# A change to a kernel

A Trainium2 kernel in raw Bass. Each change is traced through the code before it is run; then its result is given, and at the end why.

## The inputs

From the reference program:

~~~python
D_MODEL = 1024
BATCH = 1
SEQ = 512
DEPTH = 1
GLA_HEADS = 4
GLA_QK = D_MODEL // 2
GLA_V = D_MODEL
GLA_DK = GLA_QK // GLA_HEADS
GLA_DV = GLA_V // GLA_HEADS
GLA_LOWRANK = 16
GLA_LOGIT_NORM = 16.0
HGRN_EXPAND = 128
HGRN_HEADS = D_MODEL // HGRN_EXPAND
HGRN_K = D_MODEL
HGRN_V = D_MODEL
HGRN_DV = HGRN_V // HGRN_HEADS
D_FF = ((8 * D_MODEL // 3 + 255) // 256) * 256
CONV_W = 3
CHUNK = 64
EPS = 1e-6
IN_SIZES = (GLA_QK, GLA_QK, GLA_V, GLA_V, GLA_LOWRANK,
            HGRN_K, HGRN_K, HGRN_V, HGRN_V, D_MODEL, D_MODEL)
D_IN = sum(IN_SIZES)
kernel_name = "hybrid_gla_hgrn2_convffn_adaln"
_drawn_inputs = setup_inputs
def setup_inputs(seed: int = 0) -> dict:
    key = jax.random.key(seed)
    ks = jax.random.split(key, 20)
    def nrm(k, shape, scale):
        return jax.random.normal(k, shape, jnp.float32) * scale
    return {
        "x": nrm(ks[0], (BATCH, SEQ, D_MODEL), 1.0),
        "c": nrm(ks[1], (BATCH, D_MODEL), 1.0),
        "w_ada": nrm(ks[2], (DEPTH, D_MODEL, 6 * D_MODEL), 0.5 * D_MODEL ** -0.5),
        "b_ada": nrm(ks[3], (DEPTH, 6 * D_MODEL), 0.02),
        "norm_mix_w": 1.0 + nrm(ks[4], (DEPTH, D_MODEL), 0.02),
        "w_in": nrm(ks[5], (DEPTH, D_MODEL, D_IN), D_MODEL ** -0.5),
        "w_gk2": nrm(ks[6], (DEPTH, GLA_LOWRANK, GLA_QK), GLA_LOWRANK ** -0.5),
        "b_gk2": nrm(ks[7], (DEPTH, GLA_QK), 0.1),
        "gla_norm_w": 1.0 + nrm(ks[8], (DEPTH, GLA_DV), 0.02),
        "hgrn_lb": nrm(ks[9], (DEPTH + 1, HGRN_K), 0.1),
        "hgrn_norm_w": 1.0 + nrm(ks[10], (DEPTH, HGRN_DV), 0.02),
        "w_out": nrm(ks[11], (DEPTH, D_MODEL, D_MODEL), D_MODEL ** -0.5),
        "norm_ffn_w": 1.0 + nrm(ks[12], (DEPTH, D_MODEL), 0.02),
        "w_up": nrm(ks[13], (DEPTH, D_MODEL, 2 * D_FF), D_MODEL ** -0.5),
        "conv_w": nrm(ks[14], (DEPTH, CONV_W, 2 * D_FF), CONV_W ** -0.5),
        "conv_b": nrm(ks[15], (DEPTH, 2 * D_FF), 0.02),
        "w_down": nrm(ks[16], (DEPTH, D_FF, D_MODEL), D_FF ** -0.5),
        "final_norm_w": 1.0 + nrm(ks[17], (D_MODEL,), 0.02),
    }
def setup_inputs(seed=0):
    import zlib
    import numpy as np
    out = dict(_drawn_inputs(seed))
    spreads = {}
    factors = {'b_ada': 2.736,
     'norm_mix_w': 8.0,
     'w_gk2': 2.728,
     'b_gk2': 8.0,
     'gla_norm_w': 27.145,
     'hgrn_lb': 8.0,
     'hgrn_norm_w': 22.985,
     'norm_ffn_w': 22.748,
     'conv_b': 21.99,
     'final_norm_w': 8.503}
    for name, (base, spread) in spreads.items():
        noise = np.random.default_rng([zlib.crc32(name.encode()), seed]).standard_normal(out[name].shape)
        drawn = base * np.exp(spread * noise) if base else spread * noise
        out[name] = __import__('jax').numpy.asarray(drawn.astype(out[name].dtype))
    for name, factor in factors.items():
        out[name] = (out[name] * factor).astype(out[name].dtype)
    return out
~~~

## The kernel

This version passes the check below. Parts that the changes do not touch are left out, as marked.

~~~python
from contextlib import ExitStack
import concourse.bass as bass
from concourse import mybir
F32 = mybir.dt.float32
F32R = mybir.dt.float32r
BF16 = mybir.dt.bfloat16
U32 = mybir.dt.uint32
ALU = mybir.AluOpType
ACT = mybir.ActivationFunctionType
P = 128
D = 1024
T = 512
KT = D // P
# ... lines 14 to 16 left out
GROUPS = 4
# ... lines 18 to 22 left out
LOGIT_NORM = 16.0
# ... lines 24 to 34 left out
S_A, S_HQ, S_B = 8, 12, 14
RING, RAW = 6, 3
AHEAD = 4
PIECES = KT // 2
# ... lines 39 to 55 stand in the diff
EXEC = [(g, n) for g in range(GROUPS) for n in RUNS[g]]
SPLIT_AT = ({1: ((0, 6),), 6: ((0, 7), (1, 2)), 7: ((0, 12), (1, 3)), 12: ((0, 13), (1, 4)), 13: ((1, 0), (1, 1))},
            {0: ((1, 5),), 1: ((1, 6),), 2: ((1, 7),), 6: ((2, 2),), 7: ((1, 12), (2, 3)), 12: ((1, 13), (2, 4)),
             13: ((2, 0), (2, 1))},
# ... lines 60 to 63 left out
SPLITS = [(0, 0), (0, 1)] + [m for g in range(GROUPS) for n in RUNS[g] for m in SPLIT_AT[g].get(n, ())]
FIRST = PIECES + NG
# ... lines 66 to 68 left out
assert U_OUT % RING == 0 and sorted(SPLITS[:-2]) == sorted(EXEC)
# ... lines 70 to 92 left out
P11, PT1, PT2, P22, PT3, P21, PT4 = range(7)
WU = (NP + 1) // 2
# ... lines 95 to 145 left out
def slot_free(g, n):
    u = exec_of(g, n) if g < GROUPS else U_OUT
    if g < GROUPS and quad_of(n) is not None:
# ... lines 149 to 154 left out
    return PIECES + max(j for j in range(NG) if g_slot(j) == w_slot(g, n)) + 1
def act_count(g, n):
    i = EXEC.index((g, n))
    return TT + sum(not S_HQ <= m < S_B for _, m in EXEC[:i + 1])
def dve_count(g, n):
    i = EXEC.index((g, n))
    return sum(m >= S_A for _, m in EXEC[:i + 1])
def g_end(q, p):
    return 2 * G_PASSES.index((q, p)) + 1
# ... lines 164 to 175 stand in the diff
assert len(ADA_AT) == GROUPS * KT
def ada_rows_at(g, n):
    return [r for r, at in enumerate(ADA_AT) if at == (g, n)]
def build(nc, x, c, w_ada, b_ada, norm_mix_w, w_in, w_gk2, b_gk2, gla_norm_w, hgrn_lb, hgrn_norm_w,
          w_out, norm_ffn_w, w_up, conv_w, conv_b, w_down, final_norm_w, out):
    ctx = ExitStack()
    with ctx:
        def sem(name):
            return ctx.enter_context(nc.semaphore(name))
        def sbuf(stack):
            def alloc(name, shape, dt=F32):
                return stack.enter_context(nc.sbuf_tensor(name, shape, dt))
# ... lines 188 to 190 left out
        w_hi = sb("w_hi", [P, RING, KT, P], F32R)
        w_lo = sb("w_lo", [P, RING, KT, P], F32R)
# ... lines 193 to 196 left out
        ident = sb("ident", [P, P])
# ... lines 198 to 238 left out
        sg = sm("sg", [P, 2, T])
# ... lines 240 to 258 left out
        stack = sm("stack", [P, 32])
# ... lines 260 to 266 left out
        g_gate = sg_("g_gate", [P, 2 * TT, 2 * P])
# ... lines 268 to 291 left out
        load_in = [sem(f"load_in{i}") for i in range(TT + PIECES)]
# ... lines 293 to 297 left out
        ada0_in = [sem(f"ada0_in{i}") for i in range(PIECES)]
# ... lines 299 to 320 left out
        lr_done = sem("lr_done")
# ... lines 322 to 326 left out
        stack_made = sem("stack_made")
        ada_folded = sem("ada_folded")
        ada_summed = sem("ada_summed")
        h_full_made = sem("h_full_made")
        h_hi_made = sem("h_hi_made")
        h_lo_made = sem("h_lo_made")
        hi_made = sem("hi_made")
        lo_made = sem("lo_made")
        proj_done = sem("proj_done")
# ... lines 336 to 340 left out
        a_made = sem("a_made")
        t_made = sem("t_made")
        stashed = sem("stashed")
        folded = sem("folded")
        side_sig = sem("side_sig")
        side_weighed = sem("side_weighed")
# ... lines 347 to 370 left out
        sides_made = sem("sides_made")
        gated = sem("gated")
# ... lines 373 to 404 left out
        t_added = [sem(f"t_added{i}") for i in range(WU)]
# ... lines 406 to 444 left out
        def g_dest(x):
            q, p, b = G_TILES[x]
            kind, g = QUADS[2 * q + (p in (GS4, GS3))]
            t = b + 2 * (p in (GS3, GA22))
            return kind, (side_a if kind == "A" else side_b)(g, t)
        def block_at(q, k, i):
            at = G_PLACES[q][k]
            if at == 0:
                return raw[:, i].rearrange("p k c -> p (k c)").rearrange("p (a b) -> p a b", b=T)
            if at == 1:
                return (raw[:, 2] if i == 0 else g_blocks[:, 0].rearrange("p a b -> p (a b)").rearrange("p (k c) -> p k c", c=P)
                        ).rearrange("p k c -> p (k c)").rearrange("p (a b) -> p a b", b=T)
            if at == 2:
                return g_blocks[:, 1 + i]
            return g_blocks[:, 3] if i == 0 else g_block4[:]
        def block_count(q, k, i):
            at = G_PLACES[q][k]
            s_ = 2 * at + i
            return load_in[s_], (16 if s_ < TT else 32) + 32 * (q + 1)
# ... lines 464 to 468 left out
        def flat(ap):
            return ap.rearrange("p a b -> p (a b)")
        def wide_w(ring, j):
            return ring[:, g_slot(j)].rearrange("p k c -> p (k c)")
        def left_full(a):
            k0, t0 = ((0, T // 2), (0, 0), (4, 0), (4, T // 2))[a]
            return h_full[:, k0:k0 + 4, t0:t0 + T // 2]
# ... lines 476 to 520 left out
        def _(sp):
# ... lines 522 to 539 left out
            def load(u, src, free):
                if free is not None:
                    sp.wait_ge(lo_made, free)
                sp.dma_start(raw[:, raw_slot(u)], src).then_inc(raw_in[raw_slot(u)], 16)
            def block_load(q, k, i):
                if q:
                    done = {0: GA22, 1: GS3, 2: GS4, 3: G21}[G_PLACES[q - 1].index(G_PLACES[q][k])]
                    sp.wait_ge(lo_made, PIECES + g_end(q - 1, done) + i)
                for half in range(2):
                    sp.dma_start(block_at(q, k, i)[:, :, half * 2 * P:(half + 1) * 2 * P], block_src(q, k, i, half)
                                 ).then_inc(block_count(q, k, i)[0], 16)
            def block_free(place):
                done = {0: GA22, 1: GS3, 2: GS4, 3: G21}[G_PLACES[PAIRS - 1].index(place)]
                return PIECES + g_end(PAIRS - 1, done) + 1
# ... lines 554 to 558 left out
            def ada_load(r):
                if r >= GROUPS * KT:
# ... lines 561 to 563 left out
                else:
                    sp.wait_ge(side_sig, NT)
                    sp.wait_ge(side_weighed, NT)
                sp.dma_start(ada_w[:, r % 2], wada_v[:, r % KT, (2 + r // KT) * D:(3 + r // KT) * D]
# ... lines 568 to 589 stand in the diff
                unit_load(g, n)
            ada_load(0)
            ada_load(1)
            def group_loads(g):
                for n in RUNS[g]:
                    for m in SPLIT_AT[g].get(n, ()):
# ... lines 596 to 598 left out
                        elif u < U_OUT + 2:
# ... lines 600 to 608 left out
            for j in range(KT):
                if j >= 2:
                    out_load(j)
                if j == 2:
                    sp.wait_ge(o_done, 3 * GROUPS)
                    sp.wait_ge(rn_made, 2 * GROUPS)
# ... lines 615 to 636 left out
            for i in range(WU):
                u = U_DOWN + i
                sp.wait_ge(lo_made, u - RAW + 1)
                sp.dma_start(wide(raw[:, raw_slot(u)], i), down_rows(0, i, left)).then_inc(raw_in[raw_slot(u)], 16)
            for i in (3, 4, 5, 0, 1, 2):
                if i >= 3:
                    sp.wait_ge(prod_made, FT)
                else:
                    sp.wait_ge(lo_made, U_DOWN + WU)
                sp.dma_start(t_three(i), down_rows(1, i, right)).then_inc(r22_in, 16)
            for i in range(WU):
                sp.wait_ge(lo_made, U_DOWN + place(PT3, i) + 1)
# ... lines 649 to 660 left out
        def _(pool):
            pool.memset(ones[:], 1.0).then_inc(const_made, 1)
            pool.memset(ident[:], 0.0).then_inc(const_made, 1)
# ... lines 664 to 667 left out
            def row(dst, src, n):
                pool.dma_start(rows[dst % P:dst % P + n, dst // P, :], src).then_inc(rows_in, 16)
# ... lines 670 to 702 left out
            def gate_mul(x, dest, sig, weighed):
                pool.wait_ge(*sig)
                pool.tensor_tensor(sg[:, x % 2, 0:2 * P], sg[:, x % 2, 0:2 * P], sg[:, x % 2, 2 * P:T], ALU.mult
                                   ).then_inc(sides_made, 1)
# ... lines 707 to 716 stand in the diff
                gate_mul(NT + j, side_a(g, j) if j < TT else side_b(g, j - TT), (taken_act, act_count(g, n)),
                         (taken_dve, dve_count(g, n)))
            def add_block(q, k, i, dst, done):
                for half in range(2):
                    pool.dma_start(dst[:, :, half * 2 * P:(half + 1) * 2 * P], block_src(q, k, i, half), accum_op=ALU.add
                                   ).then_inc(done, 16)
# ... lines 723 to 750 stand in the diff
                    pool.wait_ge(taken_dve, dve_count(g - 1, S_HQ))
                    times_q(g - 1, 1, qry[:, 0])
                    pool.wait_ge(taken_dve, dve_count(g - 1, S_HQ + 1))
                    times_q(g - 1, 2, qry[:, 1])
# ... lines 755 to 759 left out
            g = GROUPS - 1
# ... lines 761 to 784 left out
            def add_rows(dst, k_half, i, cols_, done):
                f0 = k_half * NP + 2 * i
                pool.dma_start(dst, wdown_v[f0:f0 + len(pairs(i)), :, cols_].rearrange("f p n -> p f n"),
                               accum_op=ALU.add).then_inc(done, 16)
# ... lines 789 to 795 left out
            for i in range(WU):
                pool.wait_ge(lo_made, U_DOWN + place(PT1, i) + 1)
                add_rows(t_sum(i), 1, i, right, t_added[i])
            for i in range(WU):
                pool.wait_ge(lo_made, U_DOWN + place(PT2, i) + 1)
                add_rows(t_sum(i), 1, i, left, t_added[i])
            for i in range(WU):
                pool.wait_ge(lo_made, U_DOWN + place(P22, i) + 1)
# ... lines 804 to 807 left out
        def _(act):
            def split_hi(u, count, free):
                act.wait_ge(raw_in[raw_slot(u)], count)
                if free is not None:
                    act.wait_ge(proj_done, free)
                act.activation(w_hi[:, slot(u)].rearrange("p k c -> p (k c)"),
                               raw[:, raw_slot(u)].rearrange("p k c -> p (k c)"), ACT.Copy).then_inc(hi_made, 1)
            def split_hi_g(g, n):
                u = split_of(g, n)
                act.wait_ge(raw_in[raw_slot(u)], 16 * raw_count(u))
                act.wait_ge(proj_done, slot_free(g, n))
                act.activation(w_hi[:, w_slot(g, n)].rearrange("p k c -> p (k c)"),
# ... lines 820 to 829 stand in the diff
                    pass
                elif j < RING:
                    act.wait_ge(proj_done, PIECES)
                else:
                    act.wait_ge(proj_done, PIECES + j - RING + 1)
                act.activation(wide_w(w_hi, j), flat(block_at(q, G_BLOCK[p], i)), ACT.Copy).then_inc(hi_made, 1)
            def comb_high(a):
                act.wait_ge(a_made, a + 1)
                if a == 0:
                    act.wait_ge(ada0_summed, PIECES)
                act.activation(comb_hi[:, a], left_full(a), ACT.Copy, scale=-1.0 if a == 1 else 1.0).then_inc(p_hi_made, 1)
            def stash_product(q, p):
                at = G_STASHED.index(p)
                act.wait_ge(proj_done, PIECES + g_end(q, p) + 1)
                act.wait_ge(p_lo_made, (2, 2, 4)[at])
                act.wait_ge(a_made, 4)
                if q:
                    gone = g_tile(q - 1, (G21, GS3, GS4)[at]) + 2
                    act.wait_ge(side_weighed, gone)
                    act.wait_ge(side_sig, gone)
                for b in range(2):
                    act.activation(stash[:, at, b], ps[:, g_banks(q, p)[b]], ACT.Copy).then_inc(stashed, 1)
            def side_sigmoids(q, p):
                for b in range(2):
                    x = g_tile(q, p) + b
                    if p == GA22:
                        act.wait_ge(side_weighed, x + 1)
                        src = ps[:, g_banks(q, p)[b]]
                    else:
                        act.wait_ge(folded, g_folds(q, p) - 1 + b)
                        src = stash[:, (G21, GS3, GS4).index(p), b]
                    if x >= 2:
                        act.wait_ge(gated, x - 1)
                    else:
                        act.wait_ge(lo_made, PIECES)
                    act.activation(sg[:, x % 2], src, ACT.Sigmoid).then_inc(side_sig, 1)
# ... lines 866 to 874 left out
            def first_hi(i):
                act.wait_ge(w_first_in[i], 32)
                act.activation(w_hi[:, 0:4, 2 * i:2 * i + 2].rearrange("p u k c -> p k u c"),
                               w_first[:, 2 * i:2 * i + 2], ACT.Copy).then_inc(hi_made, 1)
# ... lines 879 to 900 left out
            for k in range(KT):
# ... lines 902 to 905 left out
                act.activation(h_full[:, k], xs[:, k % 2], ACT.Identity, bias=ada[:, k:k + 1]
                               ).then_inc(h_full_made, 1)
# ... lines 908 to 915 left out
            act.wait_ge(lr_done, 1)
            act.activation(lrT[:, :], ps[:, B_MISC], ACT.Copy).then_inc(lr_taken, 1)
            for t in range(TT):
# ... lines 919 to 938 stand in the diff
                if h == 2:
                    act.wait_ge(o_done, g * 3 + 1)
                else:
                    act.wait_ge(o_done, g * 3)
                act.activation(kp[:, s, 0:CARRIED + CHUNK], d_last[:, s, 0:CARRIED + CHUNK], ACT.Exp, scale=-inv).then_inc(exp_made, 1)
                act.activation(decay[:, h], bcum[:, s, CHUNK - 1::CHUNK], ACT.Exp, scale=inv).then_inc(exp_made, 1)
                act.activation(ks[:, s], d_ref[:, s], ACT.Exp, scale=-inv).then_inc(exp_made, 1)
                act.activation(qs[:, s], d_ref[:, s], ACT.Exp, scale=inv).then_inc(exp_made, 1)
                act.activation(qe[:, s, CHUNK:T], bcum[:, s, CHUNK:T], ACT.Exp, scale=inv).then_inc(exp_made, 1)
            def softplus(g):
                act.wait_ge(z_made, g + 1)
                act.activation(lg[:, 1], lg[:, 0], ACT.Abs).then_inc(soft_step, 1)
                act.wait_ge(soft_step, g * 3 + 1)
                act.activation(lg[:, 1], lg[:, 1], ACT.Exp, scale=-1.0).then_inc(soft_step, 1)
                act.wait_ge(soft_step, g * 3 + 2)
                act.activation(lg[:, 1], lg[:, 1], ACT.Ln, bias=one_c).then_inc(soft_step, 1)
# ... lines 955 to 993 left out
            def merged_hi(ks, tok, n):
                act.wait_ge(merged_made, 6)
                act.wait_ge(proj_done, U_OUT - NU + n + 1)
# ... lines 997 to 1002 left out
            def evacuate(g, n):
                act.wait_ge(proj_done, exec_of(g, n) + 1)
# ... lines 1005 to 1026 left out
                else:
                    j = n - S_A if n < S_HQ else n - S_B + TT
                    act.wait_ge(gated, NT + j - 1)
                    act.activation(sg[:, (NT + j) % 2], bank, ACT.Sigmoid).then_inc(taken_act, 1)
            def group(g):
                p, last = g - 1, g == GROUPS - 1
                for n in RUNS[g]:
                    splits = SPLIT_AT[g].get(n, ())
                    if n == S_HQ and not last:
                        split_hi_g(*splits[0])
# ... lines 1037 to 1039 left out
                    if n == 10 and last or n == S_HQ + 1 and not last:
                        if not last:
                            split_hi_g(*SPLIT_AT[g][n][0])
                        exps(g, 1, 1.0)
                    if n == 11 and last or n == S_HQ + 1 and not last:
# ... lines 1045 to 1052 stand in the diff
                        take_kT(p, 2)
                    if g and n == 3:
                        exps(g, 0, 1.0 / LOGIT_NORM)
                    if g and n == 4:
# ... lines 1057 to 1068 left out
                    if not (n == S_HQ + 1 and not last):
                        for m in splits:
                            split_hi_g(*m)
                    if g and n == 2:
                        softplus(g)
                    if last and n == 16:
                        merged_hi(slice(0, 6), slice(0, EARLIER), 15)
                        hgrn_rms(g)
# ... lines 1077 to 1085 stand in the diff
            def split_u(u):
                split_hi(u, 16 * raw_count(u), u - 5)
            split_hi(U_OUT + 2, 16 * raw_count(U_OUT + 2), U_OUT)
            split_hi(U_OUT + 3, 16 * raw_count(U_OUT + 3), U_OUT)
            act.wait_ge(mt_done, GROUPS * TT)
# ... lines 1091 to 1124 left out
            def conv_unit(r, m):
# ... lines 1126 to 1129 left out
                act.wait_ge(proj_done, r * 6 + u + 1)
# ... lines 1131 to 1145 left out
            def left_high(m):
# ... lines 1147 to 1149 left out
                elif p == PT1:
                    act.wait_ge(s1_made, q + 1)
                elif p == PT2:
                    act.wait_ge(s2_made, q + 1)
                elif p == P22:
                    act.wait_ge(s4_made, q + 1)
                elif p == PT3:
                    act.wait_ge(s3_made, q + 1)
                act.wait_ge(proj_done, left_free(m))
                act.activation(left_part(h_hi, m), left_of(p, k0, k1), ACT.Copy).then_inc(p_hi_made, 1)
            def down_hi(j):
                p, i = DOWN[j]
                u = U_DOWN + j
                if p == P11:
# ... lines 1164 to 1170 stand in the diff
                        act.wait_ge(r_added[i % RAW], 16 * (i // RAW + 1))
                    elif p == P22:
                        act.wait_ge(r22_in, 16 * WU)
                    else:
                        act.wait_ge(r21_in[i % RAW], 16 * (i // RAW + 1))
                    src = t_three(i)
                act.wait_ge(proj_done, u - 5)
                act.activation(wide(w_hi[:, slot(u)], i), src, ACT.Copy).then_inc(hi_made, 1)
# ... lines 1179 to 1193 left out
            for m in range(2):
# ... lines 1195 to 1199 left out
                act.wait_ge(proj_done, u + 1)
# ... lines 1201 to 1238 left out
        def _(dve):
            def split_lo(u, count):
                dve.wait_ge(hi_made, count)
                dve.tensor_tensor(w_lo[:, slot(u)].rearrange("p k c -> p (k c)"),
                                  raw[:, raw_slot(u)].rearrange("p k c -> p (k c)"),
                                  w_hi[:, slot(u)].rearrange("p k c -> p (k c)").bitcast(F32),
                                  ALU.subtract).then_inc(lo_made, 1)
# ... lines 1246 to 1253 left out
            def ada0_finish(i):
# ... lines 1255 to 1258 left out
                dve.tensor_tensor(part(ada[:, 0:16]),
                                  ps[:, 3 if i else 1, 0:P].rearrange("p (a b c) -> p a b c", b=2, c=32)[:, :, :, 0],
                                  part(vecs[:, V_BADA:V_BADA + 16]), ALU.add).then_inc(ada0_made, 1)
                dve.wait_ge(ada0_made, 2 * i + 1)
                dve.scalar_tensor_tensor(out=a_mix[:, k0:k0 + 2], in0=ada[:, 8 + k0:10 + k0], scalar=1.0,
                                         in1=vecs[:, V_NMIX + k0:V_NMIX + k0 + 2],
                                         op0=ALU.add, op1=ALU.mult).then_inc(ada0_made, 1)
                dve.wait_ge(ada0_made, 2 * i + 2)
            def x_scaled(k):
                if k >= 2:
                    dve.wait_ge(h_full_made, k - 1)
# ... lines 1270 to 1277 left out
            def first_lo(i):
                dve.wait_ge(hi_made, i + 1)
                part = w_hi[:, 0:4, 2 * i:2 * i + 2].rearrange("p u k c -> p k u c")
                dve.tensor_tensor(w_lo[:, 0:4, 2 * i:2 * i + 2].rearrange("p u k c -> p k u c"),
                                  w_first[:, 2 * i:2 * i + 2], part.bitcast(F32), ALU.subtract).then_inc(lo_made, 1)
# ... lines 1283 to 1287 left out
            def inverses(a, b, count):
                dve.wait_ge(start_act, count)
                dve.tensor_scalar(rst[:, a:b], ssq[:, a:b], 1.0 / D, EPS, ALU.mult, ALU.add).then_inc(start_dve, 1)
# ... lines 1291 to 1327 left out
            dve.tensor_tensor(lbt[:, 1], l0, lbt[:, 0], ALU.subtract).then_inc(start_dve, 1)
            dve.tensor_tensor(lbt[:, 2], l1, lbt[:, 0], ALU.subtract).then_inc(start_dve, 1)
            def block_lo(j):
                q, p, i = G_UNITS[j]
                dve.wait_ge(hi_made, PIECES + j + 1)
                dve.tensor_tensor(wide_w(w_lo, j), flat(block_at(q, G_BLOCK[p], i)), wide_w(w_hi, j).bitcast(F32),
                                  ALU.subtract).then_inc(lo_made, 1)
# ... lines 1335 to 1337 left out
            dve.tensor_tensor(lbt[:, 3], lbt[:, 1], lbt[:, 2], ALU.add).then_inc(start_dve, 1)
# ... lines 1339 to 1343 left out
            dve.tensor_scalar(omlb, lb, -1.0, 1.0, ALU.mult, ALU.add).then_inc(start_dve, 1)
            dve.wait_ge(gk2_in, 4 * 16)
            def decays(g, h, b):
# ... lines 1347 to 1352 left out
                src = lg[:, max(h - 1, 0)]
                dve.tensor_tensor_scan(bcum[:, b], scan_mask[:], src, 0.0, ALU.mult, ALU.add).then_inc(scan_made, 1)
                dve.wait_ge(scan_made, g * 3 + h + 1)
                for dst, at in ((d_last, CHUNK - 1), (d_ref, CHUNK // 2 - 1)):
                    dve.tensor_tensor(dst[:, b].rearrange("p (c t) -> p c t", t=CHUNK), b3,
                                      b3[:, :, at:at + 1].to_broadcast([P, NCH, CHUNK]),
                                      ALU.subtract).then_inc(d_made, 1)
# ... lines 1360 to 1414 left out
            def weigh(g, n):
                dve.wait_ge(taken_act, act_count(g, n))
                src = ps[:, bank_of(g, n), 0:2 * P]
# ... lines 1418 to 1423 left out
            def g_fold(q, p):
                at, bank = (G21, GS3, GS4).index(p), g_banks(q, p)
                dve.wait_ge(proj_done, PIECES + g_end(q, p) + 1)
                dve.wait_ge(stashed, g_stash(q, G_STASHED[at]) + 2)
                for b in range(2):
                    if p == G21:
                        ins = dve.tensor_tensor(stash[:, at, b], ps[:, bank[b]], stash[:, at, b], ALU.add)
                    else:
                        ins = dve.scalar_tensor_tensor(out=stash[:, at, b], in0=stash[:, at, b], scalar=-1.0, in1=ps[:, bank[b]],
                                                       op0=ALU.mult, op1=ALU.subtract)
                    ins.then_inc(folded, 1)
            def g_weigh(q, p):
                for b in range(2):
                    x = g_tile(q, p) + b
                    if p == GA22:
                        dve.wait_ge(proj_done, PIECES + g_end(q, p) + 1)
                        src = ps[:, g_banks(q, p)[b], 0:2 * P]
                    else:
                        dve.wait_ge(folded, g_folds(q, p) - 1 + b)
                        src = stash[:, (G21, GS3, GS4).index(p), b, 0:2 * P]
                    kind, dest = g_dest(x)
                    weighed_side(dest, kind, src).then_inc(side_weighed, 1)
            def g_out(q, p):
# ... lines 1447 to 1462 stand in the diff
                    dve.scalar_tensor_tensor(out=comb_lo[:, a], in0=left_full(a), scalar=-1.0, in1=comb_hi[:, a].bitcast(F32),
                                             op0=ALU.mult, op1=ALU.subtract).then_inc(p_lo_made, 1)
                else:
                    dve.tensor_tensor(comb_lo[:, a], left_full(a), comb_hi[:, a].bitcast(F32), ALU.subtract
                                      ).then_inc(p_lo_made, 1)
            def gla_y(g, t):
                dve.wait_ge(rn_made, g * 2 + 1)
                dve.wait_ge(gated, NT + t + 1 if g == GROUPS - 1 else NT)
                dve.scalar_tensor_tensor(out=side_a(g, t), in0=o_of(0, t), scalar=rn[:, t:t + 1], in1=side_a(g, t),
                                         op0=ALU.mult, op1=ALU.mult).then_inc(y_made, 1)
            def hgrn_y(g, t):
                dve.wait_ge(rn_made, g * 2 + 2)
                dve.wait_ge(gated, NT + TT + t + 1 if g == GROUPS - 1 else NT)
# ... lines 1476 to 1480 left out
            def ada_row_of(r):
# ... lines 1482 to 1491 left out
                if m == KT - 1:
                    dve.wait_ge(ada_used, r + 1)
                    dve.tensor_reduce(ada_t[:, g], ada_acc[:].rearrange("p (b j) -> p b j", j=32),
                                      mybir.AxisListType.X, ALU.add, apply_transpose=True).then_inc(ada_folded, 1)
            def gla_z(g):
                dve.wait_ge(z_done, g + 1)
                dve.tensor_scalar(lg[:, 0], ps[:, MISC_Z], vecs[:, bass.ds(g + V_BGK, 1)], None, ALU.add
                                  ).then_inc(z_made, 1)
            def gla_decays(g):
                dve.wait_ge(soft_step, g * 3 + 3)
                dve.scalar_tensor_tensor(out=lg[:, 0], in0=lg[:, 0], scalar=0.0, in1=lg[:, 1],
                                         op0=ALU.min, op1=ALU.subtract).then_inc(la_made, 1)
                dve.wait_ge(la_made, g + 1)
                decays(g, 0, 0)
            def merged_lo(ks, tok, count):
                dve.wait_ge(m_hi_made, count)
                dve.tensor_tensor(h_lo[:, ks, tok], merged[:, ks, tok], h_hi[:, ks, tok].bitcast(F32), ALU.subtract
                                  ).then_inc(m_lo_made, 1)
            def split_lo_g(g, n):
                u = split_of(g, n)
                dve.wait_ge(hi_made, u + 1)
                dve.tensor_tensor(w_lo[:, w_slot(g, n)].rearrange("p k c -> p (k c)"),
                                  raw[:, raw_slot(u)].rearrange("p k c -> p (k c)"),
                                  w_hi[:, w_slot(g, n)].rearrange("p k c -> p (k c)").bitcast(F32),
                                  ALU.subtract).then_inc(lo_made, 1)
            def next_gk2(g):
                if g:
                    dve.wait_ge(z_done, g)
# ... lines 1520 to 1557 stand in the diff
                    if g and n == 2:
                        states(p, 1)
                        states(p, 2)
                        mask_scores(p, 1)
# ... lines 1562 to 1574 left out
                        states(g, 0)
                    if late:
                        split_lo_g(*SPLIT_AT[g][n][0])
                        if g == 0:
# ... lines 1579 to 1584 stand in the diff
                        for m in SPLIT_AT[g].get(n, ()):
                            split_lo_g(*m)
                    if g and n == 4 or g == 0 and n == 6:
                        dve.wait_ge(taken_act, act_count(g, 1))
# ... lines 1589 to 1608 left out
                    if S_HQ <= n < S_B:
                        silu(g, n - S_HQ)
                    elif n >= S_A:
                        weigh(g, n)
# ... lines 1613 to 1622 stand in the diff
            hgrn_y(GROUPS - 1, TT - 1)
            split_lo(U_OUT + 2, U_OUT + 3)
            split_lo(U_OUT + 3, U_OUT + 4)
            for k in (6, 7):
                dve.wait_ge(m_hi_made, k - 1)
                dve.tensor_tensor(h_lo[:, k], ps[:, B_STATE + k - 6], h_hi[:, k].bitcast(F32), ALU.subtract
                                  ).then_inc(m_lo_made, 1)
            dve.wait_ge(ada_summed, 1)
            dve.tensor_tensor(ada[:, 16:48], ps[:, B_O, 0:32], vecs[:, V_BADA + 16:V_BADA + 48], ALU.add
# ... lines 1632 to 1635 left out
            dve.scalar_tensor_tensor(out=a_ffn, in0=ada[:, 32:40], scalar=1.0, in1=vecs[:, V_NFFN:V_NFFN + 8],
                                     op0=ALU.add, op1=ALU.mult).then_inc(a_ffn_made, 1)
# ... lines 1638 to 1642 left out
            def squares_sum(j):
# ... lines 1644 to 1646 left out
                dve.tensor_tensor(rn2[:], rn2[:], n_tmp[:, (j - 1) % 2], ALU.add).then_inc(sq2_summed, 1)
            for j in range(KT):
# ... lines 1649 to 1658 left out
                dve.wait_ge(proj_done, U_OUT + max(j, 1) + 1)
# ... lines 1660 to 1684 left out
            def taps(r, m, b, end):
                ch = r * 3 + (m // 2) + (m % 2) * FT if end is None else end + (m % 2) * FT
                dve.wait_ge(conv_a, r * 6 + b + 1)
                dve.scalar_tensor_tensor(out=conv[:, m, 1:T], in0=ps[:, m, 0:T - 1],
                                         scalar=vecs[:, bass.ds(ch + V_TAP1, 1)], in1=conv[:, m, 1:T],
                                         op0=ALU.mult, op1=ALU.add).then_inc(conv_b_, 1)
                dve.wait_ge(conv_b_, r * 6 + b + 1)
                dve.scalar_tensor_tensor(out=conv[:, m, 2:T], in0=ps[:, m, 0:T - 2],
                                         scalar=vecs[:, bass.ds(ch + V_TAP0, 1)], in1=conv[:, m, 2:T],
                                         op0=ALU.mult, op1=ALU.add).then_inc(conv_made, 1)
# ... lines 1695 to 1708 left out
            def down_lo(j):
                p, i = DOWN[j]
                u = U_DOWN + j
                src = wide(raw[:, raw_slot(u)], i) if p == P11 else t_sum(i) if p in (PT1, PT2, PT4) else t_three(i)
                dve.wait_ge(hi_made, u + 1)
                dve.tensor_tensor(wide(w_lo[:, slot(u)], i), src, wide(w_hi[:, slot(u)], i).bitcast(F32), ALU.subtract
                                  ).then_inc(lo_made, 1)
# ... lines 1716 to 1720 left out
            def s2(q):
                k0, k1 = A_RANGES[q]
                dve.wait_ge(p_lo_made, LEFT0 + A_OF[PT1, q] + 1)
                dve.scalar_tensor_tensor(out=left_of(PT2, k0, k1), in0=left_of(PT2, k0, k1), scalar=-1.0,
                                         in1=left_of(P11, k0, k1), op0=ALU.mult, op1=ALU.subtract).then_inc(s2_made, 1)
            def s4(q):
# ... lines 1727 to 1730 left out
                dve.scalar_tensor_tensor(out=left_of(P22, k0, k1), in0=left_of(P21, k0, k1), scalar=-1.0,
                                         in1=left_of(PT2, k0, k1), op0=ALU.mult, op1=ALU.subtract).then_inc(s4_made, 1)
            def s3(q):
                k0, k1 = A_RANGES[q]
                dve.wait_ge(s4_made, q + 1)
                dve.wait_ge(p_lo_made, LEFT0 + A_OF[PT2, q] + 1)
                dve.scalar_tensor_tensor(out=left_of(PT3, k0, k1), in0=left_of(PT3, k0, k1), scalar=-1.0,
                                         in1=left_of(PT4, k0, k1), op0=ALU.mult, op1=ALU.subtract).then_inc(s3_made, 1)
# ... lines 1739 to 1750 left out
            def fold(n):
                p, i, half, plus = FOLDS[n]
                dve.wait_ge(proj_done, U_DOWN + place(p, WU - 1) + 1)
# ... lines 1754 to 2240 left out
~~~

## The check

Each version is built for the chip and then run in the instruction-level simulator with its race detector on. The run must end, and the outputs must be finite and agree with the reference within bounds. A version can fail by a data race, a semaphore race, a deadlock, NaN or inf, wrong values, a read of memory that it has not written, or a refusal by the build. The simulator fills memory that was never written with NaN and refuses most reads of bytes that still belong to an earlier tile.

## Change 1, to the kernel above

~~~diff
--- before.py
+++ after.py
@@ -39,17 +39,17 @@
 QUADS = [("A", 0), ("A", 1), ("A", 2), ("B", 0), ("B", 1), ("B", 2)]
 PAIRS = len(QUADS) // 2
 G11, GS1, GS2, GS4, GS3, G21, GA22 = range(7)
-G_PASSES = ([(0, p) for p in (G11, G21, GS1, GS2, GS4, GS3)] + [(1, G11), (0, GA22)]
-            + [(1, p) for p in (GS1, GS2, GS4, GS3, G21, GA22)]
-            + [(2, p) for p in (G11, GS1, GS2, GS4, GS3, G21, GA22)])
+G_PASSES = ([(0, G11), (0, G21), (1, G11)] + [(0, p) for p in (GS1, GS2, GS4, GS3)] + [(1, G21), (0, GA22)]
+            + [(1, p) for p in (GS1, GS2, GS4, GS3)] + [(2, G11), (1, GA22)]
+            + [(2, p) for p in (GS1, GS2, GS4, GS3, G21, GA22)])
 G_UNITS = [(q, p, i) for q, p in G_PASSES for i in range(2)]
 NG = len(G_UNITS)
 G_TILES = [(q, p, b) for q, p in G_PASSES if p in (GS4, GS3, G21, GA22) for b in range(2)]
 NT = len(G_TILES)
 G_STASHED = (G11, GS1, GS2)
-G_SUMS = {GS1: (0, 1), GS2: (0, 2)}
 G_BLOCK = {G11: 0, GS1: 0, GS2: 0, GA22: 0, GS3: 1, GS4: 2, G21: 3}
-G_PLACES = ((0, 2, 3, 1), (1, 3, 2, 0), (2, 3, 0, 1))
+G_PLACES = ((0, 2, 3, 1), (1, 2, 0, 3), (3, 2, 0, 1))
+G_ORDER = ((0, 3, 2, 1), (0, 3, 1, 2), (0, 2, 1, 3))
 G_X, G_Y, G_Z = ((6, 7), (4, 5), (6, 7)), (0, 1), (2, 3)
 LEFT0 = 4
 RUNS = ((0, 1, 6, 7, 12, 13), tuple(range(8)) + (12, 13), tuple(range(8)) + (12, 13), tuple(range(NU)))
@@ -164,12 +164,18 @@
 def g_tile(q, p):
     return G_TILES.index((q, p, 0))
 def g_stash(q, p):
-    return 6 * q + 2 * G_STASHED.index(p)
+    return 2 * [at for at in G_PASSES if at[1] in G_STASHED].index((q, p))
 def g_folds(q, p):
     return sum(pp != GA22 for _, pp, _ in G_TILES[:g_tile(q, p)]) + 2
 def g_added(q):
     return 32 * (q + 1)
-G_END = {g_end(q, p): (q, p) for q, p in G_PASSES}
+G_OUTS = (GS4, GS3, G21, GA22)
+STASH_AT = {g_end(q, p) + RING + {(0, G11): 1, (1, G11): 3}.get((q, p), 0): (q, p) for q, p in G_PASSES if p in G_STASHED}
+FOLD_STEP = {g_end(q, p) + RING + {(0, G21): 2}.get((q, p), 0): (q, p) for q, p in G_PASSES if p in G_OUTS}
+SIG_STEP = {j + 1: at for j, at in FOLD_STEP.items()}
+GATE_STEP = {j + 3: at for j, at in FOLD_STEP.items()}
+COMB_STEP = {4: 0, 6: 1, 8: 2, 10: 3}
+assert len(STASH_AT) == 3 * PAIRS and len(FOLD_STEP) == 4 * PAIRS
 ADA_STEPS = {0: (7, 7, 12, 13), 1: (1, 2, 3, 3, 4, 4, 5, 6), 2: (1, 2, 3, 3, 4, 4, 5, 6),
              3: (1, 2, 3, 3, 4, 4, 5, 6, 8, 9, 10, 11)}
 ADA_AT = [(g, n) for g in range(GROUPS) for n in ADA_STEPS[g]]
@@ -568,22 +574,24 @@
                              ).then_inc(ada_in[r % 2], 16)
             sp.wait_ge(x_turned, 2 * TT)
             sp.wait_ge(start_act, 8)
-            for k in (0, 3):
+            for k in G_ORDER[0][:2]:
                 for i in range(2):
                     block_load(0, k, i)
             sp.wait_ge(hi_made, PIECES)
-            for k in (1, 2):
+            for k in G_ORDER[0][2:]:
                 for i in range(2):
                     if k == 2 and i == 1:
                         sp.wait_ge(lo_made, PIECES)
                     block_load(0, k, i)
             sp.dma_start(gnw_b[:], gla_norm_w.to_broadcast([P, 2 * P])).then_inc(nw_in, 16)
             sp.dma_start(hnw_b[:], hgrn_norm_w.to_broadcast([P, P])).then_inc(nw_in, 16)
+            for i in range(2):
+                block_load(1, 0, i)
             sp.wait_ge(xT_made_act, 2)
             sp.wait_ge(xT_made_dve, X_DVE)
             sp.dma_start(xT_dram, xT[:]).then_inc(xT_out, 16)
             for q in range(1, PAIRS):
-                for k in (0, 1, 2, 3):
+                for k in G_ORDER[q][2 - q:]:
                     for i in range(2):
                         block_load(q, k, i)
             for g, n in SPLITS[:RAW]:
@@ -707,10 +715,6 @@
                 pool.wait_ge(*weighed)
                 pool.wait_ge(sides_made, x + 1)
                 pool.tensor_tensor(dest, dest, sg[:, x % 2, 0:2 * P], ALU.mult).then_inc(gated, 1)
-            def g_gates(q, p):
-                for b in range(2):
-                    x = g_tile(q, p) + b
-                    gate_mul(x, g_dest(x)[1], (side_sig, x + 1), (side_weighed, x + 1))
             def last_gate(j):
                 n = S_A + j if j < TT else S_B + j - TT
                 g = GROUPS - 1
@@ -723,28 +727,20 @@
             def both(g, t):
                 pool.wait_ge(y_made, g * 3 * TT + TT + 2 * t + 2)
                 pool.tensor_tensor(side_a(g, t), side_a(g, t), side_b(g, t), ALU.add).then_inc(summed, 1)
-            pool.wait_ge(h_full_made, KT)
-            pool.wait_ge(lr_done, 1)
-            pool.tensor_tensor(left_full(0), left_full(3), left_full(0), ALU.subtract).then_inc(a_made, 1)
-            pool.wait_ge(a_made, 1)
-            pool.tensor_tensor(left_full(1), left_full(0), left_full(1), ALU.add).then_inc(a_made, 1)
-            pool.wait_ge(a_made, 2)
-            pool.tensor_tensor(left_full(2), left_full(1), left_full(2), ALU.subtract).then_inc(a_made, 1)
-            pool.tensor_tensor(left_full(3), left_full(1), left_full(3), ALU.subtract).then_inc(a_made, 1)
             for j in range(NG):
-                if j - RING in G_END and G_END[j - RING][1] in (GS4, GS3, G21, GA22):
-                    g_gates(*G_END[j - RING])
-                if j + 2 < NG and G_UNITS[j + 2][1] == GS1:
-                    q, p, i = G_UNITS[j + 2]
-                    pool.wait_ge(t_made, 4 * q + i + 1)
+                q, p, i = G_UNITS[j]
+                if p == G11:
+                    pool.wait_ge(lo_made, PIECES + j + 1)
+                    if q:
+                        pool.wait_ge(hi_made, PIECES + 2 * G_PASSES.index((q - 1, GS1)) + i + 1)
+                    add_block(q, 1, i, block_at(q, 0, i), t_added[4 + i])
+                if p == GS1 and q or p == G21 and q == 0:
+                    pool.wait_ge(*block_count(q, 1, i))
                     add_block(q, 2, i, block_at(q, 1, i), t_added[i])
-                q, p, i = G_UNITS[j]
                 if p == GS2:
                     pool.wait_ge(lo_made, PIECES + j + 1)
                     add_block(q, 3, i, block_at(q, 0, i), t_added[2 + i])
-            for p in (GS3, G21, GA22):
-                g_gates(PAIRS - 1, p)
-            pool.wait_ge(proj_done, PIECES + NG)
+            pool.wait_ge(proj_done, PIECES + g_end(PAIRS - 1, GS4) + 1)
             pool.memset(sT[:], 0.0).then_inc(mask_made, 1)
             for g in range(GROUPS):
                 if g:
@@ -820,10 +816,10 @@
                                raw[:, raw_slot(u)].rearrange("p k c -> p (k c)"), ACT.Copy).then_inc(hi_made, 1)
             def block_hi(j):
                 q, p, i = G_UNITS[j]
-                if p in G_SUMS:
-                    act.wait_ge(t_made, 4 * q + 2 * (p == GS2) + i + 1)
-                elif p in (GS3, GA22):
-                    act.wait_ge(t_added[i if p == GS3 else 2 + i], g_added(q))
+                if p == GS2:
+                    act.wait_ge(t_made, 2 * q + i + 1)
+                elif p in (GS1, GS3, GA22):
+                    act.wait_ge(t_added[{GS3: 0, GA22: 2, GS1: 4}[p] + i], g_added(q))
                 else:
                     act.wait_ge(*block_count(q, G_BLOCK[p], i))
                 if j < 2:
@@ -919,20 +915,13 @@
                 act.wait_ge(proj_done, t + 1)
                 act.activation(v[:, t], ps[:, V_BANKS[t]], ACT.Copy).then_inc(taken_act, 1)
             for j in range(2, NG):
-                if j - RING in G_END and G_END[j - RING][1] in G_STASHED:
-                    stash_product(*G_END[j - RING])
-                q, p, i = G_UNITS[j]
-                if q == 0 and i == 0 and p in (GS1, GS2, GS4, GS3):
-                    comb_high((GS1, GS2, GS4, GS3).index(p))
+                if j in STASH_AT:
+                    stash_product(*STASH_AT[j])
+                if j in COMB_STEP:
+                    comb_high(COMB_STEP[j])
                 block_hi(j)
-                if j - RING - 1 in G_END and G_END[j - RING - 1][1] in (GS4, GS3, G21, GA22):
-                    side_sigmoids(*G_END[j - RING - 1])
-            split_hi_g(0, 0)
-            side_sigmoids(PAIRS - 1, GS4)
-            split_hi_g(0, 1)
-            side_sigmoids(PAIRS - 1, GS3)
-            side_sigmoids(PAIRS - 1, G21)
-            side_sigmoids(PAIRS - 1, GA22)
+                if j in SIG_STEP:
+                    side_sigmoids(*SIG_STEP[j])
             def exps(g, h, inv):
                 s = h % 2
                 act.wait_ge(d_made, g * 6 + 2 * h + 2)
@@ -1045,8 +1034,6 @@
                         exps(g, 2, 1.0)
                         if not last:
                             split_hi_g(*SPLIT_AT[g][n][1])
-                    if g == 0 and n == 6:
-                        exps(g, 0, 1.0 / LOGIT_NORM)
                     if g and n == 0:
                         gla_rms(p)
                         take_kT(p, 1)
@@ -1077,9 +1064,16 @@
                     if last and n == 17:
                         merged_hi(slice(0, 6), slice(EARLIER, EARLY), 16)
                         merged_hi(slice(0, 2), slice(EARLY, T), 17)
+                    if g == 0 and n == 1:
+                        exps(g, 0, 1.0 / LOGIT_NORM)
                     evacuate(g, n)
-                    if g == 0 and n == 0:
-                        softplus(g)
+            side_sigmoids(PAIRS - 1, GS4)
+            split_hi_g(0, 0)
+            split_hi_g(0, 1)
+            side_sigmoids(PAIRS - 1, GS3)
+            side_sigmoids(PAIRS - 1, G21)
+            softplus(0)
+            side_sigmoids(PAIRS - 1, GA22)
             for g in range(GROUPS):
                 group(g)
             merged_hi(slice(2, 6), slice(EARLY, T), 17)
@@ -1164,7 +1158,7 @@
                     act.wait_ge(raw_in[raw_slot(u)], 16 * raw_count(u))
                     src = wide(raw[:, raw_slot(u)], i)
                 elif p in (PT1, PT2, PT4):
-                    act.wait_ge(t_added[i], {PT1: 16, PT2: 32, PT4: 48}[p] + (g_added(PAIRS - 1) if i < 4 else 0))
+                    act.wait_ge(t_added[i], {PT1: 16, PT2: 32, PT4: 48}[p] + g_added(PAIRS - 1))
                     src = t_sum(i)
                 else:
                     if p == PT3:
@@ -1447,16 +1441,29 @@
                 if p != GA22:
                     g_fold(q, p)
                 g_weigh(q, p)
+            def g_gate(q, p):
+                for b in range(2):
+                    x = g_tile(q, p) + b
+                    dve.wait_ge(side_sig, x + 1)
+                    dve.tensor_tensor(sg[:, x % 2, 0:2 * P], sg[:, x % 2, 0:2 * P], sg[:, x % 2, 2 * P:T], ALU.mult
+                                      ).then_inc(sides_made, 1)
+                for b in range(2):
+                    x = g_tile(q, p) + b
+                    dest = g_dest(x)[1]
+                    dve.wait_ge(side_weighed, x + 1)
+                    dve.wait_ge(sides_made, x + 1)
+                    dve.tensor_tensor(dest, dest, sg[:, x % 2, 0:2 * P], ALU.mult).then_inc(gated, 1)
             def g_sum(j):
                 q, p, i = G_UNITS[j]
-                a, b = G_SUMS[p]
-                if p == GS1:
-                    dve.wait_ge(lo_made, PIECES + 2 * G_PASSES.index((q, G11)) + i + 1)
-                else:
-                    dve.wait_ge(lo_made, PIECES + 2 * G_PASSES.index((q, GS1)) + i + 1)
-                dve.wait_ge(*block_count(q, b, i))
-                dve.tensor_tensor(flat(block_at(q, a, i)), flat(block_at(q, a, i)), flat(block_at(q, b, i)), ALU.add
+                dve.wait_ge(lo_made, PIECES + 2 * G_PASSES.index((q, GS1)) + i + 1)
+                dve.wait_ge(*block_count(q, 2, i))
+                dve.tensor_tensor(flat(block_at(q, 0, i)), flat(block_at(q, 0, i)), flat(block_at(q, 2, i)), ALU.add
                                   ).then_inc(t_made, 1)
+            def left_sum(a):
+                src, op = ((3, ALU.subtract), (0, ALU.add), (1, ALU.subtract), (1, ALU.subtract))[a]
+                if a in (1, 2):
+                    dve.wait_ge(a_made, a)
+                dve.tensor_tensor(left_full(a), left_full(src), left_full(a), op).then_inc(a_made, 1)
             def comb_low(a):
                 dve.wait_ge(p_hi_made, a + 1)
                 if a == 1:
@@ -1520,38 +1527,47 @@
                 dve.tensor_copy(gk2_g[:], gk2[:, g * P:(g + 1) * P]).then_inc(gk2_made, 1)
             next_gk2(0)
             for j in range(2, NG):
-                if j - RING in G_END and G_END[j - RING][1] in (GS4, GS3, G21, GA22):
-                    if j - RING == min(g_end(0, p) for p in (GS4, GS3, G21)):
+                if j in FOLD_STEP:
+                    if j == min(FOLD_STEP):
                         dve.wait_ge(nw_in, 32)
                         for w_b in (gnw_b, hnw_b):
                             dve.tensor_scalar(w_b[:], w_b[:], qscale, None, ALU.mult).then_inc(nw_made, 1)
                         dve.wait_ge(nw_made, 2)
                         dve.wait_ge(xT_out, 16)
-                    g_out(*G_END[j - RING])
-                q, p, i = G_UNITS[j]
-                if q == 0 and i == 0 and p in (GS1, GS2, GS4, GS3):
-                    comb_low((GS1, GS2, GS4, GS3).index(p))
+                    g_out(*FOLD_STEP[j])
+                if j in COMB_STEP:
+                    comb_low(COMB_STEP[j])
                 block_lo(j)
-                if j + 2 < NG and G_UNITS[j + 2][1] in G_SUMS:
+                if j == 2:
+                    dve.wait_ge(h_full_made, KT)
+                    dve.wait_ge(lr_done, 1)
+                if j + 2 in COMB_STEP:
+                    left_sum(COMB_STEP[j + 2])
+                if j + 2 < NG and G_UNITS[j + 2][1] == GS2:
                     g_sum(j + 2)
-            split_lo_g(0, 0)
-            g_out(PAIRS - 1, GS3)
-            split_lo_g(0, 1)
-            g_out(PAIRS - 1, G21)
-            g_out(PAIRS - 1, GA22)
+                if j in GATE_STEP:
+                    g_gate(*GATE_STEP[j])
+            for j in range(NG, NG + RING + 3):
+                if j in FOLD_STEP:
+                    g_out(*FOLD_STEP[j])
+                if j in GATE_STEP:
+                    g_gate(*GATE_STEP[j])
+                if j == NG:
+                    split_lo_g(0, 0)
+                if j == NG + 2:
+                    split_lo_g(0, 1)
+                if j == max(FOLD_STEP) - 1:
+                    gla_z(0)
             dve.wait_ge(mask_made, 5)
-            dve.wait_ge(side_sig, NT)
-            dve.tensor_reduce(stack[:], ident[:].rearrange("p (b j) -> p j b", j=32),
-                              mybir.AxisListType.X, ALU.add).then_inc(stack_made, 1)
             def group(g):
                 p, last = g - 1, g == GROUPS - 1
                 for n in RUNS[g]:
                     late = n == S_HQ + 1 and not last
                     if g == 0 and n == 0:
-                        gla_z(0)
                         next_gk2(1)
-                    if g == 0 and n == 1:
                         gla_decays(0)
+                        dve.tensor_reduce(stack[:], ident[:].rearrange("p (b j) -> p j b", j=32),
+                                          mybir.AxisListType.X, ALU.add).then_inc(stack_made, 1)
                     if g and n == 1:
                         for t in range(TT):
                             gla_y(p, t)
@@ -1579,6 +1595,7 @@
                             states(g, 0)
                         decays(g, 2, 0)
                         times_k(g, 1)
+                        gla_z(g + 1)
                         times_k(g, 2)
                         split_lo_g(*SPLIT_AT[g][n][1])
                     else:
@@ -1613,10 +1630,8 @@
                     if n == 16:
                         for t in range(TT - 1):
                             hgrn_y(g, t)
-                    if late:
-                        gla_z(g + 1)
-                        if g + 2 < GROUPS:
-                            next_gk2(g + 2)
+                    if late and g + 2 < GROUPS:
+                        next_gk2(g + 2)
             for g in range(GROUPS):
                 group(g)
             merged_lo(slice(2, 6), slice(EARLY, T), 4)
~~~

### Trace

1. The diff in order.
 - Constants: `G_PASSES` is reordered, `G_SUMS` removed, `G_PLACES` changed and `G_ORDER` added.
 - Counts: `g_stash` now follows pass order. `STASH_AT`, `FOLD_STEP`, `SIG_STEP`, `GATE_STEP` and `COMB_STEP` replace `G_END`.
 - SP: block loads are reordered, and block (1,0) is loaded earlier.
 - Pool: `g_gates` and the four `left_full` subtractions and additions (sem `a_made`) are removed. The accumulate DMAs now include block 1 onto block 0 with `t_added[4+i]`.
 - ACT: `block_hi` waits change, stash/comb/sigmoid steps come from tables, and `exps` and `softplus` move. `down_hi` adds `g_added` for every i.
 - DVE: `g_gate` is new (sems `sides_made`, `gated`). `g_sum` shrinks to GS2. `left_sum` is new (sem `a_made`). The fold and gate loops, `gla_z`, `stack` and `gla_decays` move.

2. The order of passes.
 - By index: 0 (0,G11), 1 (0,G21), 2 (1,G11), 3 (0,GS1), 4 (0,GS2), 5 (0,GS4), 6 (0,GS3), 7 (1,G21), 8 (0,GA22), 9 (1,GS1), 10 (1,GS2), 11 (1,GS4), 12 (1,GS3), 13 (2,G11), 14 (1,GA22), 15 to 20 (2,GS1), (2,GS2), (2,GS4), (2,GS3), (2,G21), (2,GA22).
 - This gives NG = 42 and NT = 24. `g_end` is twice the index plus 1, and RING = 6.

3. The step tables.
 - `STASH_AT`: (0,G11) at 1+6+1 = 8, (0,GS1) at 13, (1,G11) at 5+6+3 = 14, (0,GS2) at 15, (1,GS1) at 25, (1,GS2) at 27, (2,G11) at 33, (2,GS1) at 37, (2,GS2) at 39. There are nine keys, all below 42.
 - `FOLD_STEP`: 11, 17, 19, 21, 23, 29, 31, 35, 41, 43, 45, 47. Twelve keys, so the assert holds.
 - Gates run at 14 up to 50, and the second DVE loop reaches 50. The sigmoids at 42, 44, 46 and 48 fall outside ACT's loop and are the four explicit calls after it. The tables are complete.

4. Does `g_stash` match the order in which ACT stashes?
 - ACT stashes (0,GS1) at 13, before (1,G11) at 14. `g_stash` puts (1,G11) at 2 and (0,GS1) at 4.
 - The fold of (1,G21) at step 21 therefore waits for `stashed` 4, while its data is complete at 6.
 - On the same DVE queue, the fold of (0,GS4) at step 17 has already waited for `g_stash(0, GS2) + 2` = 8. That wait covers the earlier mismatch.

5. The removed Pool block and its replacement.
 - Pool waited for `h_full_made` KT and `lr_done` 1, then did the four sums. DVE repeats both waits at `if j == 2:`.
 - `left_sum(1)` waits for `a_made` 1 and `left_sum(2)` for 2. `left_sum(3)` reads `left_full(1)`, whose completion `left_sum(2)` already waited for. The operands are SBUF tensors, legal on VectorE.
 - The data order inside `left_sum` closes.

6. When does each `left_sum` run? The line is `if j + 2 in COMB_STEP: left_sum(COMB_STEP[j + 2])`, and `COMB_STEP = {4: 0, 6: 1, 8: 2, 10: 3}`.
 - j = 2 runs a = 0, j = 4 runs a = 1, j = 6 runs a = 2, j = 8 runs a = 3.
 - In each trip it stands after `block_lo(j)`. So `a_made` becomes 4 only after DVE has passed `block_lo(8)`.

7. What does `block_lo(8)` need? Its line is `dve.wait_ge(hi_made, PIECES + j + 1)`, that is PIECES + 9.
 - `first_hi` supplies PIECES increments and each `block_hi` one, so the ninth is `block_hi(8)` on ACT.

8. What does ACT do at j = 8? The loop runs `if j in STASH_AT: stash_product(*STASH_AT[j])` first, then `comb_high(2)`, then `block_hi(8)`.
 - `STASH_AT[8]` is (0,G11). `stash_product` waits for `proj_done` PIECES+2, then `p_lo_made` 2, then unconditionally `act.wait_ge(a_made, 4)`.
 - `p_lo_made` 2 comes from `comb_low(1)` at DVE step 6, which can run.
 - `a_made` stands at most at 3, from `left_sum(0..2)` at DVE steps 2, 4 and 6.

9. Is there another way for `a_made` to reach 4?
 - The four Pool increments are deleted, and the added lines increment it only in `left_sum`. Four waits and four sums match one for one.
 - Could DVE reach `left_sum(3)` earlier? Nothing in the loop calls it before `block_lo(8)`, and each engine runs its own instruction stream in order, with its waits blocking what follows.
 - ACT thus waits for DVE's `left_sum(3)`, DVE's `block_lo(8)` waits for ACT's `block_hi(8)`, and `block_hi(8)` stands behind the stash. The cycle holds on every schedule.
 - In the old code the sums were on Pool, behind no wait on ACT's or DVE's step loop, so the same wait was harmless.

10. Are earlier trips safe enough to reach that point?
 - ACT at j = 4 does `comb_high(0)`, waiting for `a_made` 1 from DVE step 2. At j = 6, `comb_high(1)` waits for 2 from step 4. Both are supplied.
 - Units 4 and 5 are (1,G11), loaded through `block_load(1, 0, i)`. Place 1 was used by k = 3 in `G_PLACES[0]`, so `done` is G21, and the wait is `lo_made` PIECES + 3 + 1 + i... corrected: `g_end(0, G21)` is 3, so the wait is PIECES + 3 + i, that is the splits of units 2 and 3, reached before unit 4.
 - Pool at j = 0 and 1 adds block 1 to block 0 after `lo_made` PIECES+1 and +2. GS1 for q = 0 then waits for `t_added[4+i]` 32, which `add_block`'s two halves give.
 - Whether PE's left-out waits stop earlier is not shown; no printed line stops the queues before step 8.

11. Remaining places, briefly.
 - The DVE function `g_gate` takes the name of the SBUF tensor `g_gate`. It shadows the tensor only inside the DVE body; whether a left-out helper there indexes the tensor is not shown.
 - `t_added[4+i]` for i = 0, 1 now also reaches 96, and `down_hi` adds `g_added(PAIRS - 1)` = 96 for every i. For six entries (4+i at most 5) this agrees if WU is 6, as `t_three`'s list of six suggests.
 - `gla_z(0)` at j = 46 precedes ACT's `softplus(0)`, which precedes the GA22 sigmoids; the fold at 47 does not depend on it.

12. Weighing. The name shadowing is only possible and rests on unseen lines. The ACT and DVE cycle at step 8 is certain from printed lines: `a_made` 4 needs `hi_made` PIECES+9, and that needs `a_made` 4. The forecast is that both engines stop and the run never ends.

Verdict before the run: it deadlocks (chance of passing: 4 in 100).

### Result

The version deadlocked.

~~~text
DeadlockException: Deadlock detected!
simulate(): machine quiescent with 16 timeline(s) still parked — deadlock:
  core 0 I-107: parked on SemWait { wait: SyncWait { sync_type: semaphore, id: 156, ant_name: Some("lo_made"), wait_mode: sem_ge_imm, wait_value: Some(15), wait_reg: None }, receive_overhead_ns: 0 }
  core 0 I-2478: parked on SemWait { wait: SyncWait { sync_type: semaphore, id: 246, ant_name: Some("p_hi_made"), wait_mode: sem_ge_imm, wait_value: Some(3), wait_reg: None }, receive_overhead_ns: 7 }
  core 0 I-4516: parked on SemWait { wait: SyncWait { sync_type: semaphore, id: 165, ant_name: Some("stashed"), wait_mode: sem_ge_imm, wait_value: Some(2), wait_reg: None }, receive_overhead_ns: 12 }
  core 0 I-498: parked on SemWait { wait: SyncWait { sync_type: semaphore, id: 156, ant_name: Some("lo_made"), wait_mode: sem_ge_imm, wait_value: Some(13), wait_reg: None }, receive_overhead_ns: 8 }
[cut]
~~~

## Trying a fix

Steps 8 and 9 found it. `p_hi_made` 3 is DVE's `comb_low(2)`, just ahead of `block_lo(8)`; `lo_made` 13 is Pool's j = 8, 15 SP's `block_load(1, 3, 0)`; `stashed` 2 awaits ACT, whose entry is cut. `left_sum(3)` must precede step 8; the stash's wait stays.

~~~diff
--- before.py
+++ after.py
@@ -1542,6 +1542,6 @@
                     dve.wait_ge(h_full_made, KT)
                     dve.wait_ge(lr_done, 1)
-                if j + 2 in COMB_STEP:
-                    left_sum(COMB_STEP[j + 2])
+                for a in {2: (0,), 4: (1,), 6: (2, 3)}.get(j, ()):
+                    left_sum(a)
                 if j + 2 < NG and G_UNITS[j + 2][1] == GS2:
                     g_sum(j + 2)
~~~

`left_sum(3)` needs only `left_full(1)`, covered by the `a_made` 2 wait of `left_sum(2)`, so at j = 6 all four increments arrive before ACT's step 8 and the stash can run. The increments keep their order on one queue. The risk lies further on: the moved `gla_z`, the earlier `memset` of `sT` and bank waits in left-out PE lines were never reached, and the changed `g_stash` order might still mislead one of them. Chance of passing: 57 in 100.

The patched version passed the check.

The patched version passes; it was not run on a chip. The run confirms the cure: `a_made` 4 is still demanded, and `left_sum(3)` now runs at j = 6. ACT's entry is cut from the message, so its park on `a_made` 4 is borne out by this patch, which moves only that increment. No part of the change is lost; one more sum stands ahead of `g_sum(8)`. "must precede step 8" is too strong: the head of DVE's step 8, ahead of `comb_low(2)`, would break the cycle too. A later step for (0,G11) in `STASH_AT` might, but that rests on left-out PE lines; neither was run. "arrive before ACT's step 8" is also too strong: ACT may reach the stash first and wait there. What the patch gives is that none of the four increments depends on ACT's step 8. "needs only `left_full(1)`" is false: it also reads and overwrites `left_full(3)`. The `h_full_made` wait at j = 2 covers that data, and the `a_made` 1 wait in `left_sum(1)` covers the earlier read by `left_sum(0)`.

## Why change 1 failed

The deciding rule comes from the code: each queue obeys its waits in order, and here the increment that a wait needs stood behind a wait on the waiter. Before the change Pool made the four sums, and it waited for neither queue between them. A chip would hang too; the Trainium skill's page "Debugging Trainium Hangs" names unsatisfiable semaphore waits as a cause (not run).

The trace in hindsight. The forecast was right, and the cause too. Step 8 decided it, and it holds. Step 9 leaves out a nearer link: DVE parks in `comb_low(2)`, just before the `block_lo(8)` that it names; either link closes the cycle. Its "Four waits" counts only those of `comb_high`; `stash_product` and `left_sum` wait on `a_made` too. Step 10 rested on left-out PE lines; the message agrees that DVE reached step 8, and so did ACT, since DVE had passed `block_lo(7)`. Step 11 left open the name `g_gate` and the guess that WU is 6; the patched version keeps both lines, so neither fails the check.

To carry over. When an increment moves to another queue or to a later place on its queue, find, for each wait that needs it, such as `a_made` 4, where the last increment that it counts now stands and every wait before that increment on its queue. None of these may depend, directly or through other queues, on anything that stands behind the waiter.
